# A change to a kernel

A Trainium2 kernel in Tile for eight cores. Each change is traced through the code before it is run; then its result is given, and at the end why.

## The inputs

From the reference program:

~~~python
D_MODEL = 1024
BATCH = 1
SEQ = 256
DEPTH = 2
DEC_BATCH = 1
DEC_SEQ = 256
PAST_LEN = 128
HEAD_DIM = 64
N_HEADS_A = 8
N_KV_A = 2
N_HEADS_B = 8
N_KV_B = 2
WIDTH_A = N_HEADS_A * HEAD_DIM
WIDTH_B = N_HEADS_B * HEAD_DIM
KVW_A = N_KV_A * HEAD_DIM
KVW_B = N_KV_B * HEAD_DIM
MIX_WIDTH = WIDTH_A + WIDTH_B
IN_WIDTH = WIDTH_A + 2 * KVW_A + WIDTH_B + 2 * KVW_B
Q_BLOCK = 128
BAND_BLOCK = 128
WINDOW = 128
ROPE_THETA = 10000.0
GRID_W = 64
D_FF = 2816
CONV_W = 3
D_PLE = 256
NORM_EPS = 1e-5
QK_EPS = 1e-6
ALPHA = (2 * DEPTH) ** 0.25
BETA = (8 * DEPTH) ** -0.25
kernel_name = 'hymba_axial_window_sink_encoder'
F32 = jnp.float32
_drawn_inputs = setup_float32
def setup_float32(seed: int = 0) -> dict:
    key = jax.random.key(0)
    ks = jax.random.split(key, 24)
    nrm = lambda k, shp, s: jax.random.normal(k, shp, F32) * s
    return {
        'x_prompt': nrm(ks[0], (BATCH, SEQ, D_MODEL), 1.0),
        'x_sample': nrm(ks[1], (DEC_BATCH, DEC_SEQ, D_MODEL), 1.0),
        'p_prompt': nrm(ks[2], (DEPTH, BATCH, SEQ, D_PLE), 1.0),
        'p_sample': nrm(ks[3], (DEPTH, DEC_BATCH, DEC_SEQ, D_PLE), 1.0),
        'ln0_g': 1.0 + nrm(ks[4], (D_MODEL,), 0.02),
        'ln0_b': nrm(ks[5], (D_MODEL,), 0.02),
        'w_in': nrm(ks[6], (DEPTH, D_MODEL, IN_WIDTH), D_MODEL ** -0.5),
        'q_norm': 1.0 + nrm(ks[7], (DEPTH, HEAD_DIM), 0.02),
        'k_norm': 1.0 + nrm(ks[8], (DEPTH, HEAD_DIM), 0.02),
        'sink': nrm(ks[9], (DEPTH, N_HEADS_B), 1.0),
        'out_norm_a': 1.0 + nrm(ks[10], (DEPTH, WIDTH_A), 0.02),
        'out_norm_b': 1.0 + nrm(ks[11], (DEPTH, WIDTH_B), 0.02),
        'w_out': nrm(ks[12], (DEPTH, MIX_WIDTH, D_MODEL), BETA * MIX_WIDTH ** -0.5),
        'ln1_g': 1.0 + nrm(ks[13], (DEPTH, D_MODEL), 0.02),
        'ln1_b': nrm(ks[14], (DEPTH, D_MODEL), 0.02),
        'w_up': nrm(ks[15], (DEPTH, D_MODEL, 2 * D_FF), D_MODEL ** -0.5),
        'conv_w': nrm(ks[16], (DEPTH, CONV_W, D_FF), CONV_W ** -0.5),
        'conv_b': nrm(ks[17], (DEPTH, D_FF), 0.01),
        'w_down': nrm(ks[18], (DEPTH, D_FF, D_MODEL), BETA * D_FF ** -0.5),
        'ln2_g': 1.0 + nrm(ks[19], (DEPTH, D_MODEL), 0.02),
        'ln2_b': nrm(ks[20], (DEPTH, D_MODEL), 0.02),
        'w_ple': nrm(ks[21], (DEPTH, D_PLE, D_MODEL), BETA * D_PLE ** -0.5),
        'w_ple_gate': nrm(ks[22], (DEPTH, D_MODEL, D_MODEL), D_MODEL ** -0.5),
        'b_ple_gate': nrm(ks[23], (DEPTH, D_MODEL), 0.01),
    }
def setup_float32(seed=0):
    import zlib
    import numpy as np
    out = dict(_drawn_inputs(seed))
    spreads = {}
    factors = {'q_norm': 8.0,
     'k_norm': 8.0,
     'sink': 8.0,
     'out_norm_a': 6.965,
     'out_norm_b': 7.031,
     'conv_b': 8.0,
     'b_ple_gate': 8.0}
    for name, (base, spread) in spreads.items():
        noise = np.random.default_rng([zlib.crc32(name.encode()), seed]).standard_normal(out[name].shape)
        drawn = base * np.exp(spread * noise) if base else spread * noise
        out[name] = __import__('jax').numpy.asarray(drawn.astype(out[name].dtype))
    for name, factor in factors.items():
        out[name] = (out[name] * factor).astype(out[name].dtype)
    return out
def setup_inputs():
    return {k: jnp.asarray(v).astype(jnp.bfloat16) for k, v in setup_float32(0).items()}
~~~

## The kernel

This version passes the check below. Parts that the changes do not touch are left out, as marked.

~~~python
import math
import numpy as np
import ml_dtypes
from concourse import mybir, bass
F32 = mybir.dt.float32
BF = mybir.dt.bfloat16
H = mybir.dt.float16
AF = mybir.ActivationFunctionType
ALU = mybir.AluOpType
ET = mybir.EngineType
D, S, FF = 1024, 256, 2816
FC = FF // 8
ALPHA = 4.0 ** 0.25
NEG = -1e30
EPS = 1e-5
QKE = 1e-6
ALL8 = ("core_a", "core_b", "hbm")
def input_shard_spec():
    return {
        "w_in": (None, None, "core_a"),
        "conv_w": (None, None, ALL8),
        "conv_b": (None, ALL8),
        "w_down": (None, ALL8, None),
    }
# ... lines 25 to 65 left out
def kernel(tc, ins, outs):
    nc = tc.nc
    PE, DVE, ACT, POOL, SP = nc.tensor, nc.vector, nc.scalar, nc.gpsimd, nc.sync
    t_fix, t_typ = _tables()
    d_fix = nc.inline_tensor(t_fix, name="c_fix")
    d_typ = nc.inline_tensor(t_typ, name="c_typ")
    def mm(out, l, r, start, stop):
        return PE.matmul(out, lhsT=l, rhs=r, start=start, stop=stop)
    with tc.tile_pool(name="const", bufs=1) as cp, tc.tile_pool(name="w", bufs=1) as wp, \
            tc.tile_pool(name="exch", bufs=1) as ep, tc.tile_pool(name="act", bufs=1) as ap, \
            tc.tile_pool(name="psum", bufs=8, space=bass.MemoryType.PSUM) as pp, \
            tc.manual_schedule(engines={ET.PE, ET.DVE, ET.Activation, ET.Pool}):
        def ps(shape, dt=F32):
            return pp.tile(shape, dt, name="ps", tag="ps")
        def T(shape, dt, name, bufs=1, tag=None):
            return ap.tile(shape, dt, name=name, bufs=bufs, tag=tag or name)
        def F1(shape, name):
            full = ap.tile([128, 512], F32, name=name, tag="f2k", bufs=7)
            return full[0:shape[0]]
        o_all = ep.tile([128, 8, 64], H, name="o_all")
        xt_all = [ep.tile([128, 2, 8, 4, 64], H, name=f"xt_all{i}") for i in range(2)]
        acc = ep.tile([128, 8, 512], H, name="acc")
        fin = [xt_all[0][:, i].bitcast(BF).rearrange("p r k t -> p r (k t)") for i in range(2)]
        x_tok = T([128, 4, 1024], BF, "x_tok", tag="b8b")
        xin = (ins["x_prompt"], ins["x_sample"])
        win = [wp.tile([128, 8, 256], BF, name=f"win{l}") for l in range(2)]
        wo_ = wp.tile([128, 8, 1024], BF, name="wo")
        wo = [wo_, wo_]
        whl = wp.tile([128, 8, 512], H, name="whl", tag="wd1")
        whi, wlo = whl[:, :, 0:256], whl[:, :, 256:512]
        wg = wp.tile([128, 8, 1024], BF, name="wg")
        wpl = wp.tile([128, 2, 1024], BF, name="wpl")
        wu = [wp.tile([128, 8, 2 * FC], BF, name="wu0"), None]
        wd = [wp.tile([128, 3, 1024], BF, name="wd0"), None]
# ... lines 100 to 102 left out
        fix = cp.tile([128, 641], F32, name="fix")
        rows0 = cp.tile([16, 128], BF, name="rows0")
# ... lines 105 to 111 left out
        identf, pair, npair = (fix[:, 257 + i * 128:257 + (i + 1) * 128] for i in range(3))
        chain = []
        depth = [5]
        def load(out, in_):
            i = SP.dma_start(out=out, in_=in_)
            if len(chain) >= depth[0]:
                tc.add_manual_dep(
                    i.ins, chain[-depth[0]].ins.name,
                    mybir.DependencyInfo(mybir.DependencyClass.Sync, mybir.DependencyReason.DATA),
                    reason="load pacing",
                )
            chain.append(i)
        def kview(name, l):
            return ins[name][l].rearrange("(k p) n -> p k n", p=128)
        def load_in(l, ld):
            w = kview("w_in", l)
            ld(win[l][:, :, 0:128], w[:, :, bass.ds(sub * 128, 128)])
            for j in range(2):
                ld(win[l][:, :, 128 + j * 64:192 + j * 64], w[:, :, bass.ds((sub // 2) * 64 + 512 + j * 128, 64)])
        def load_rows(t, name, l):
            w = kview(name, l)
            for i in range(w.shape[1]):
                load(t[:, i, :], w[:, i, :])
        def load_up(l):
            if l == 1:
                wu[1] = wp.tile([128, 8, 2 * FC], BF, name="wu1")
            w = kview("w_up", l)
            for c0, n in ((0, 176), (176, 176)):
                for gv in range(2):
                    load(wu[l][:, :, gv * FC + c0:gv * FC + c0 + n], w[:, :, bass.ds(pid * FC + gv * FF + c0, n)])
        def load_down(l):
            if l == 1:
                wd[1] = wp.tile([128, 3, 1024], BF, name="wd1", tag="wd1")
            for k in range(3):
                n = 128 if k < 2 else 96
                load(wd[l][0:n, k, :], ins["w_down"][l][k * 128:k * 128 + n, :])
        def load_gate(l):
            load_rows(wg, "w_ple_gate", l)
            load_rows(wpl, "w_ple", l)
        def plain(out, in_):
            SP.dma_start(out=out, in_=in_)
        def x_load(a):
            SP.dma_start(out=x_tok[:, a, :], in_=xin[a // 2][0, (a % 2) * 128:(a % 2) * 128 + 128, :])
# ... lines 155 to 157 left out
        tt = cp.tile([128, 528], F32, name="tt")
        SP.dma_start(out=tt[:], in_=d_typ[bass.ds(typ, 1)].rearrange("a p c -> (a p) c"))
        SP.dma_start(out=fix[:, 64:641], in_=d_fix[:, 64:641])
# ... lines 161 to 164 left out
        gqk = cp.tile([128, 2, 2, 64], BF, name="gqk")
# ... lines 166 to 168 left out
        snk = cp.tile([128, 2, 2], BF, name="snk")
        for l in range(2):
            SP.dma_start(out=snk[:, l, :], in_=ins["sink"][l:l + 1, bass.ds(sub * 2, 2)].to_broadcast([128, 2]))
        rows = cp.tile([80, 128], BF, name="rows")
        x_own2 = T([128, 2, 512], BF, "x_own2", 7, tag="f2k")
        vb = cp.tile([128, 10, 512], BF, name="vb")
        bg = cp.tile([2, 2, 512], BF, name="bg")
        crow = cp.tile([8, FC], BF, name="crow")
# ... lines 177 to 180 left out
        for s in range(2):
            for h in range(2):
                SP.dma_start(out=x_own2[h * 64:(h + 1) * 64, s, :], in_=xin[s][0, bass.ds(sub * 64, 64), h * 512:(h + 1) * 512])
        for i in range(0, 8, 2):
            load(wo_[:, i:i + 2, :], kview("w_out", 0)[:, i:i + 2, :])
        SP.dma_start(out=rows[64:72, :], in_=ins["out_norm_a"][:].rearrange("l (k p) -> (l k) p", p=128))
        SP.dma_start(out=rows[72:80, :], in_=ins["out_norm_b"][:].rearrange("l (k p) -> (l k) p", p=128))
        for i, nm in enumerate(("ln1_g", "ln1_b", "ln2_g", "ln2_b")):
            SP.dma_start(out=rows[i * 16:(i + 1) * 16, :], in_=ins[nm][:].rearrange("l (k p) -> (l k) p", p=128))
        SP.dma_start(out=bg[:], in_=ins["b_ple_gate"][:].rearrange("l (q f) -> q l f", q=2))
        for l in range(2):
            SP.dma_start(out=crow[l * 4:l * 4 + 3, :], in_=ins["conv_w"][l])
            SP.dma_start(out=crow[l * 4 + 3:l * 4 + 4, :], in_=ins["conv_b"][l:l + 1, :])
        for s, nm in enumerate(("p_prompt", "p_sample")):
            for l in range(2):
                SP.dma_start(out=p_in2[l * 64:l * 64 + 64, s, :], in_=ins[nm][l, 0, bass.ds(sub * 64, 64), :])
        load_up(0)
        load_gate(0)
        load_down(0)
        depth[0] = 2
        for i, nm in ((2, "ln1_g"), (4, "ln1_b"), (6, "ln2_g"), (8, "ln2_b")):
            for h in range(2):
                load(vb[h * 64:(h + 1) * 64, i:i + 2, :], ins[nm][:, h * 512:(h + 1) * 512].unsqueeze(0).to_broadcast([64, 2, 512]))
        load_in(1, load)
        nhalf = cp.tile([128, 6], F32, name="nhalf")
        DVE.memset(nhalf[:], -0.5)
        ACT.preload_act_table_set("exp_and_others")
        identb = cp.tile([128, 128], BF, name="identb")
        DVE.tensor_copy(identb[:], ident)
        t = ps([128, 16], BF)
        PE.transpose(t[:], rows0[:], identb[0:16, 0:16])
        gbT = cp.tile([128, 8, 2], BF, name="gbT")
        DVE.tensor_copy(gbT[:].rearrange("p k g -> p g k"), t[:].rearrange("p (g k) -> p g k", g=2))
        g0 = cp.tile([128, 8], F32, name="g0")
        DVE.tensor_copy(g0[:], t[:, 0:8])
        c12 = cp.tile([2, 256], F32, name="c12")
        gT = cp.tile([128, 80], F32, name="gT")
        tab = cp.tile([128, 2, 2, 2, 3, 64], F32, name="tab")
        gm = cp.tile([128, 2, 2, 2, 64], F32, name="gm")
        snf = cp.tile([128, 2, 2], F32, name="snf")
        ccol = cp.tile([128, 3, 8], F32, name="ccol")
        pT = cp.tile([128, 2, 128], BF, name="pT")
        nsnk = cp.tile([128, 2, 2], F32, name="nsnk")
        epsr = cp.tile([1, 130], F32, name="epsr")
# ... lines 225 to 227 left out
        def tables(l):
            for w in range(2):
                POOL.tensor_scalar(gm[:, l, w, 0, :], in0=gqk[:, l, w, :], scalar1=1.0, scalar2=isA, op0=ALU.subtract, op1=ALU.mult)
                POOL.tensor_scalar(gm[:, l, w, 0, :], in0=gm[:, l, w, 0, :], scalar1=1.0, scalar2=(1.0, 8.0)[w], op0=ALU.add, op1=ALU.mult)
                POOL.tensor_copy(
# ... lines 233 to 235 left out
                for c in range(2):
# ... lines 237 to 239 left out
                    POOL.tensor_tensor(o, in0=i0, in1=i1, op=ALU.mult)
        def make_gT():
            t = ps([128, 80], BF)
            PE.transpose(t[:], rows[:], identb[0:80, 0:80])
            ACT.activation(gT[:], t[:], AF.Copy)
        def consts_b():
# ... lines 246 to 251 left out
            DVE.tensor_scalar(p_in[:], in0=p_in2[:, 0, :], scalar1=isA, scalar2=None, op0=ALU.mult)
            DVE.scalar_tensor_tensor(p_in[:], in0=p_in2[:, 1, :], scalar=isB, in1=p_in[:], op0=ALU.mult, op1=ALU.add)
            t = ps([128, 2, 128], BF)
            for k in range(2):
                PE.transpose(t[:, k, :], p_in[:, k * 128:(k + 1) * 128], identb[:])
            ACT.activation(pT[:], t[:], AF.Copy)
        def warm(n):
            t = ps([128, 512])
            for _ in range(n):
                mm(t[:], ident, cb[:, 0:512], True, True)
        outs_all = [x[:] for x in (o_all, xt_all[0], xt_all[1], acc)]
        with tc.collective(replica_groups=[list(range(8))], shared_outs=outs_all, sems=20) as cc:
            def sem(l, i):
                return cc.sems[l * 9 + i]
            def stat_tile():
                t = ps([128, 2])
                mm(t[:], epsr[:, 0:128], epsr[:, 128:130], True, False)
                return t
            def half(dst, st, i, **kw):
                c = slice(i * 256, i * 256 + 256)
                DVE.scalar_tensor_tensor(dst[:, c], accum_out=st[:, i, 0:1], op1=ALU.add, **{k: (v[:, c] if k in ("in0", "in1") else v) for k, v in kw.items()})
                junk = T([128, 256], H, "junk", 2)
                ACT.activation(junk[:], dst[:, c], AF.Square, accum_out=st[:, i, 1:2])
            def normalise(h, st, t, xn, w=4):
                mm(t[:], npair, st[:, 0], False, False)
                mm(t[:], npair, st[:, 1], False, True)
                if w:
                    warm(w)
                va = T([128, 4], F32, "va")
                DVE.tensor_copy(va[:, 0:2], t[:])
                DVE.scalar_tensor_tensor(va[:, 2:3], in0=va[:, 0:1], scalar=va[:, 0:1], in1=va[:, 1:2], op0=ALU.mult, op1=ALU.add)
                DVE.tensor_scalar(va[:, 2:3], in0=va[:, 2:3], scalar1=-1.0, scalar2=EPS, op0=ALU.mult, op1=ALU.max)
                POOL.tensor_tensor(va[:, 3:4], in0=va[:, 2:3], in1=nhalf[:, 0:1], op=ALU.pow)
                DVE.tensor_scalar(xn[:], in0=h[:], scalar1=va[:, 0:1], scalar2=va[:, 3:4], op0=ALU.add, op1=ALU.mult)
            def gather(xn, gi, l, slot, sm):
                t = ps([128, 4, 128], H)
                xs = T([128, 2, 4, 64], H, "xs")
                dst = xt_all[slot]
                for c in range(4):
                    PE.transpose(t[:, c, :], xn[:, c * 128:(c + 1) * 128], ident)
                for pc, h in ((0, 0), (0, 1), (1, 0), (1, 1)):
                    for c in range(2):
                        kb = h * 4 + pc * 2 + c
                        gc, bc = (gT[:, i * 16 + l * 8 + kb:i * 16 + l * 8 + kb + 1] for i in (gi, gi + 1))
                        o, i = xs[:, pc, h * 2 + c, :], t[:, pc * 2 + c, h * 64:(h + 1) * 64]
                        if (pc, h) == (1, 1):
                            ACT.activation(o, i, AF.Identity, scale=gc, bias=bc)
                        else:
                            DVE.tensor_scalar(o, in0=i, scalar1=gc, scalar2=bc, op0=ALU.mult, op1=ALU.add)
                for pc in range(2):
                    cc.remote_dma_broadcast_einops(
                        dst[:, pc].rearrange("p r k t -> p r (k t)"), xs[:, pc].rearrange("p k t -> p (k t)"),
                        remote_sem=sm[pc], repeat="R p f -> S p R f")
                return xs
            def resid(xn, vi):
                xa = T([128, 512], F32, "xa")
                DVE.scalar_tensor_tensor(xa[:], in0=xn[:], scalar=ALPHA, in1=vb[:, vi, :], op0=ALU.mult, op1=ALU.mult)
                DVE.scalar_tensor_tensor(xa[:], in0=vb[:, vi + 2 if vi else 1, :], scalar=ALPHA, in1=xa[:], op0=ALU.mult, op1=ALU.add)
                return xa
            def arrived(slot, sm):
                for pc in range(2):
                    cc.wait_inc(sm[pc], 16, acquire=[xt_all[slot][:, pc]])
            KB = [((kb % 4) // 2, (kb // 4) * 2 + kb % 2) for kb in range(8)]
            KORD = [0, 1, 4, 5, 2, 3, 6, 7]
            xT = wp.tile([128, 8, 2, S], BF, name="xT", tag="wu1")
# ... lines 317 to 320 left out
            st3 = T([128, 4, 2], F32, "st3")
            row2 = T([128, 4, 128], F32, "row2", 7, tag="f2k")[0:2]
            ed = T([128, 2, 2, 3], F32, "ed")
            def intake(a):
                t = ps([128, 8, 128], BF)
                for k in range(8):
                    PE.transpose(t[:, k, :], x_tok[:, a, k * 128:(k + 1) * 128], identb[:])
                o = xT[:, :, a // 2, (a % 2) * 128:(a % 2) * 128 + 128]
                if a % 2 == 0:
                    ACT.activation(o, t[:], AF.Copy)
                else:
                    DVE.tensor_copy(o, t[:])
            def bnst(a):
                for j in range(2):
                    DVE.bn_stats(bn[:, a, j, :], x_tok[:, a, j * 512:(j + 1) * 512])
                DVE.bn_aggr(mv[:, a, :], bn[:, a].rearrange("p j n -> p (j n)"))
            def stats(s):
                m = mv[:, 2 * s:2 * s + 2, :]
                DVE.tensor_scalar(sd2[:, s], in0=m[:, :, 1], scalar1=EPS, scalar2=None, op0=ALU.add)
                POOL.tensor_tensor(rstd[:, s], in0=sd2[:, s], in1=nhalf[:, 0:2], op=ALU.pow)
                DVE.tensor_scalar(st3[:, 2 * s:2 * s + 2, 0], in0=m[:, :, 0], scalar1=-1.0, scalar2=None, op0=ALU.mult)
                DVE.tensor_tensor(ed[:, s], in0=e3, in1=sd2[:, s].unsqueeze(2).to_broadcast([128, 2, 3]), op=ALU.mult)
                DVE.tensor_tensor(st3[:, 2 * s:2 * s + 2, 1], in0=sd2[:, s], in1=rstd[:, s], op=ALU.mult)
            def stats_row(s):
                t = ps([2, 2, 128])
                for a in range(2):
                    mm(t[:, a, :], st3[:, 2 * s + a, :], identf, True, True)
                ACT.activation(row2[:, 2 * s:2 * s + 2, :], t[:], AF.Copy)
            pz = {}
            def proj0():
                for s in range(2):
                    pz[s] = ps([128, 2, 256])
                for w, n in ((whi, 256), (wlo, 192)):
                    for kb in range(8):
                        for s in range(2):
                            for a in range(2):
                                mm(pz[s][:, a, 0:n], xT[:, kb, s, a * 128:(a + 1) * 128], w[:, kb, 0:n], w is whi and kb == 0 and a == 0, w is wlo and kb == 7 and a == 1)
                        if w is whi and kb == 7:
                            stats_row(0)
                            stats_row(1)
                        if w is wlo and kb == 5:
                            proj0b(0)
                            proj0b(1)
            def proj0b(s):
                for a in range(2):
                    mm(pz[s][:, a, :], row2[:, 2 * s + a, :], c12[:], False, False)
            def proj1(s):
                t = pz[s] = ps([128, 2, 256])
                for a in range(2):
                    for i, kb in enumerate(KORD):
                        pc, c = KB[kb]
                        r0 = 4 * s + 2 * a
                        for r in range(2):
                            mm(t[r * 64:(r + 1) * 64, a, :], xt_all[1][:, pc, r0 + r, c, :], win[1][:, kb, :], i == 0, i == 7)
            intake(0)
            bnst(0)
            intake(1)
            bnst(1)
            intake(2)
            intake(3)
            sq3 = F1([128, 512], "sq3").bitcast(H)
            a3 = T([128, 2], F32, "a3")
            ACT.activation(sq3, x_tok[:, 3, :], AF.Square, scale=1.0 / 32, accum_out=a3[:, 1:2])
            sq4 = F1([128, 512], "sq4").bitcast(H)
            ACT.activation(sq4, x_tok[:, 3, :], AF.Identity, scale=1.0 / 1024, accum_out=mv[:, 3, 0:1])
            bnst(2)
            stats(0)
            DVE.scalar_tensor_tensor(mv[:, 3, 1:2], in0=mv[:, 3, 0:1], scalar=mv[:, 3, 0:1], in1=a3[:, 1:2], op0=ALU.mult, op1=ALU.subtract)
            DVE.tensor_scalar(mv[:, 3, 1:2], in0=mv[:, 3, 1:2], scalar1=-1.0, scalar2=0.0, op0=ALU.mult, op1=ALU.max)
            stats(1)
            tables(0)
            POOL.tensor_scalar(snf[:], in0=snk[:], scalar1=isB, scalar2=negA, op0=ALU.mult, op1=ALU.add)
            POOL.tensor_scalar(nsnk[:], in0=snf[:], scalar1=-1.0, scalar2=None, op0=ALU.mult)
            for kb in range(8):
                ACT.activation(whi[:, kb, :], win[0][:, kb, :], AF.Copy, scale=g0[:, kb:kb + 1])
                DVE.scalar_tensor_tensor(wlo[:, kb, :], in0=win[0][:, kb, :], scalar=g0[:, kb:kb + 1], in1=whi[:, kb, :], op0=ALU.mult, op1=ALU.subtract)
            t = ps([2, 256])
            for kb in range(8):
                mm(t[:], gbT[:, kb, :], win[0][:, kb, :], kb == 0, kb == 7)
            ACT.activation(c12[0:2, :], t[:], AF.Copy)
            proj0()
            st = T([128, 2, 2], F32, "st")
            h0 = F1([128, 512], "h0")
            h0b = F1([128, 512], "h0b")
            xn0 = T([128, 512], F32, "xn0", 7, tag="f2k")
            DVE.tensor_scalar(h0b[:], in0=x_own2[:, 1, :], scalar1=isB, scalar2=None, op0=ALU.mult)
            tst = stat_tile()
            for i in range(2):
                half(h0, st, i, in0=x_own2[:, 0, :], scalar=isA, in1=h0b, op0=ALU.mult)
            st_0, h_0 = st, h0
            xa = None
            for l in range(2):
                qkT = T([128, 2, 2, S], H, "qkT")
                v_sb = T([128, 2, 2, 64], H, "v_sb")
                t1s, rss, sqs = {}, {}, {}
                pairs = "p a (i two) -> p a i two"
                def rope_a(s):
                    z = pz[s]
                    sq = T([128, 2, 192], F32, "sq", 2)
                    ACT.activation(sq[:], z[:, :, 0:192], AF.Square)
                    sqs[s] = sq
                def rope_a2(s):
                    z, sq = pz[s], sqs[s]
                    ss = T([128, 2, 3], F32, "ss", 2)
                    DVE.tensor_reduce(out=ss[:], in_=sq[:].rearrange("p a (h d) -> p a h d", h=3), axis=mybir.AxisListType.X, op=ALU.add)
                    DVE.scalar_tensor_tensor(ss[:], in0=ss[:], scalar=isA, in1=ed[:, s] if l == 0 else e3, op0=ALU.mult, op1=ALU.add)
                    rs = rss[s] = T([128, 2, 3], F32, "rs", 2)
                    POOL.tensor_tensor(rs[:].rearrange("p a h -> p (a h)"), in0=ss[:].rearrange("p a h -> p (a h)"), in1=nhalf[:, 0:6], op=ALU.pow)
                    t1 = t1s[s] = T([128, 2, 192], F32, "t1", 2)
                    DVE.tensor_tensor(t1[:], in0=z[:, :, 0:192], in1=tab[:, l, 0].rearrange("p a h d -> p a (h d)"), op=ALU.mult)
                def v_out(s):
                    for a in range(2):
                        ACT.activation(v_sb[:, s, a, :], pz[s][:, a, 192:256], AF.Copy, scale=rstd[:, s, a:a + 1] if l == 0 else 1.0)
                def rope_b(s):
                    z, t1 = pz[s], t1s[s]
                    t2 = T([128, 2, 192], F32, "t2")
                    DVE.tensor_tensor(
                        t2[:].rearrange(pairs, two=2), in0=z[:, :, 0:192].rearrange(pairs, two=2)[:, :, :, ::-1],
                        in1=tab[:, l, 1].rearrange("p a h (i two) -> p a (h i) two", two=2), op=ALU.mult)
                    DVE.tensor_tensor(t1[:], in0=t1[:], in1=t2[:], op=ALU.add)
                def rope_c(s):
                    t1, rs = t1s[s], rss[s]
                    qkr = T([128, 2, 4, 64], H, "qkr", 2)
                    t1v = t1[:].rearrange("p a (h d) -> p a h d", h=3)
                    DVE.tensor_tensor(
                        qkr[:, :, 0:2, :], in0=t1v[:, :, 0:2, :],
                        in1=rs[:, :, 0:2].unsqueeze(3).to_broadcast([128, 2, 2, 64]), op=ALU.mult)
                    DVE.tensor_tensor(
                        qkr[:, :, 2:4, :], in0=t1v[:, :, 2:3, :].to_broadcast([128, 2, 2, 64]),
                        in1=rs[:, :, 2:3].unsqueeze(3).to_broadcast([128, 2, 2, 64]), op=ALU.mult)
                    t = ps([128, 2, 2, 128], H)
                    for j in range(2):
                        for a in range(2):
                            PE.transpose(t[:, j, a, :], qkr[:, a, 2 * j:2 * j + 2, :].rearrange("p h d -> p (h d)"), ident)
                    o = qkT[:, :, s, :].rearrange("p j (a t) -> p j a t", a=2)
                    if s == 0:
                        ACT.activation(o, t[:], AF.Copy)
                    else:
                        DVE.tensor_copy(o, t[:])
                o_send = T([128, 8, 64], H, "o_send")
                scp, Ps, dens, ess, nms, PTs = {}, {}, {}, {}, {}, {}
                def masks(s):
                    for j in range(2):
                        scp[s, j] = ps([128, 2, S])
                        mm(scp[s, j][:], identb[:], mask, True, False)
                def scores(s):
                    for j in range(2):
                        for a in range(2):
                            mm(scp[s, j][:, a, :], qkT[j * 64:(j + 1) * 64, 0, s, a * 128:(a + 1) * 128], qkT[j * 64:(j + 1) * 64, 1, s, :], False, a == 1)
                def rowmax(s, j):
                    mx = T([128, 2], F32, "mx", 4)
                    DVE.tensor_reduce(out=mx[:], in_=scp[s, j][:], axis=mybir.AxisListType.X, op=ALU.max)
                    nms[s, j] = T([128, 2], F32, "nmx", 4)
                    DVE.tensor_scalar(nms[s, j][:], in0=mx[:], scalar1=-1.0, scalar2=nsnk[:, l, j:j + 1], op0=ALU.mult, op1=ALU.min)
                def expo(s, j):
                    P = Ps[s, j] = T([128, 2, S], H, "P", 4)
                    den = dens[s, j] = T([128, 2], F32, "den", 4)
                    es = ess[s, j] = T([128, 2], F32, "es", 4)
                    for a in range(2):
                        ACT.activation(P[:, a, :], scp[s, j][:, a, :], AF.Exp, bias=nms[s, j][:, a:a + 1], accum_out=den[:, a:a + 1])
                    ACT.activation(es[:], nms[s, j][:], AF.Exp, bias=snf[:, l, j:j + 1])
                def norm_p(s, j):
                    P, den, es = Ps[s, j], dens[s, j], ess[s, j]
                    DVE.tensor_tensor(den[:], in0=den[:], in1=es[:], op=ALU.add)
                    DVE.reciprocal(den[:], den[:])
                    for a in range(2):
                        DVE.tensor_scalar(P[:, a, :], in0=P[:, a, :], scalar1=den[:, a:a + 1], scalar2=None, op0=ALU.mult)
                def ptr(s, j):
                    P = Ps[s, j]
                    t = ps([128, 2, 2, 128], H)
                    for k in range(2):
                        for a in range(2):
                            PE.transpose(t[:, k, a, :], P[:, a, k * 128:(k + 1) * 128], ident)
                    PTs[s, j] = T([128, 2, 2, 128], H, "PT", 4)
                    DVE.tensor_copy(PTs[s, j][:], t[:])
                pos = {}
                def pv(s, j):
                    if j == 0:
                        pos[s] = ps([128, 256])
                    po = pos[s]
                    for k in range(2):
                        mm(po[j * 64:(j + 1) * 64, :], v_sb[:, s, k, :], PTs[s, j][:, k, :, :].rearrange("p a t -> p (a t)"), k == 0, k == 1)
                    if j == 1:
                        ACT.activation(o_send[:, s * 4:s * 4 + 4, :].rearrange("p r t -> p (r t)"), po[:], AF.Copy)
                if l == 1:
                    proj1(0)
                    proj1(1)
                masks(0)
                masks(1)
                rope_a(0)
                rope_a2(0)
                rope_a(1)
                rope_b(0)
                v_out(0)
                rope_c(0)
                scores(0)
                rope_a2(1)
                v_out(1)
                rowmax(0, 0)
                expo(0, 0)
                rowmax(0, 1)
                expo(0, 1)
                rope_b(1)
                rope_c(1)
                scores(1)
                norm_p(0, 0)
                ptr(0, 0)
                rowmax(1, 0)
                expo(1, 0)
                norm_p(0, 1)
                ptr(0, 1)
                pv(0, 0)
                rowmax(1, 1)
                expo(1, 1)
                pv(0, 1)
                if l == 0:
                    make_gT()
                    normalise(h_0, st_0, tst, xn0, 0)
                norm_p(1, 0)
                ptr(1, 0)
                pv(1, 0)
                norm_p(1, 1)
                ptr(1, 1)
                pv(1, 1)
                cc.remote_dma_broadcast_einops(o_all[:], o_send[:], remote_sem=sem(l, 0), rearrange="R p S f -> S p R f")
                if l == 0:
                    xa = resid(xn0, 0)
                warm(5)
                cc.wait_inc(sem(l, 0), 16, acquire=[o_all[:]])
                sqo = T([128, 8, 64], H, "sqo")
# ... lines 551 to 553 left out
                for ab in range(2):
                    DVE.tensor_tensor(og[:, ab * 4:ab * 4 + 4, :], in0=o_all[:, ab * 4:ab * 4 + 4, :],
                                      in1=gsl[:, ab, :].unsqueeze(2).to_broadcast([128, 4, 64]), op=ALU.mult)
                pm = [ps([128, 512]) for _ in range(2)]
                pr = ps([128, 2])
                def oproj(ab):
                    for k in range(4):
                        kb = ab * 4 + k
                        for h in range(2):
                            mm(pm[ab][h * 64:(h + 1) * 64, :], og[:, kb, :], wo[l][:, kb, h * 512:(h + 1) * 512], k == 0, k == 3)
                oproj(0)
                for ab in range(2):
                    for k in range(4):
                        for h in range(2):
                            mm(pr[h * 64:(h + 1) * 64, ab:ab + 1], sqo[:, ab * 4 + k, :], o512, k == 0, k == 3)
                oproj(1)
                rr = T([128, 2], F32, "rr")
                DVE.tensor_scalar(rr[:], in0=pr[:], scalar1=EPS, scalar2=None, op0=ALU.add)
                POOL.tensor_tensor(rr[:], in0=rr[:], in1=nhalf[:, 0:2], op=ALU.pow)
                h1 = T([128, 512], F32, "h1")
                st = T([128, 2, 2], F32, "st")
                tst = stat_tile()
                warm(3)
                DVE.scalar_tensor_tensor(xa[:], in0=pm[0][:], scalar=rr[:, 0:1], in1=xa[:], op0=ALU.mult, op1=ALU.add)
                for i in range(2):
                    half(h1, st, i, in0=pm[1], scalar=rr[:, 1:2], in1=xa, op0=ALU.mult)
                xn = T([128, 512], H, "xn")
                normalise(h1, st, tst, xn)
                sm = (sem(l, 1), sem(l, 2))
                xs = gather(xn, 0, l, 0, sm)
                if l == 0:
                    consts_b()
                xa = resid(xn, 2 + l)
                arrived(0, sm)
                if l == 0:
                    load_up(1)
                    load_rows(wo[1], "w_out", 1)
                pg = ps([128, 512])
                for h in range(2):
                    mm(pg[h * 64:(h + 1) * 64, :], sel[:, h * 64:(h + 1) * 64], bg[:, l, :], True, False)
                for kb in KORD:
                    pc, c = KB[kb]
                    for h in range(2):
                        mm(pg[h * 64:(h + 1) * 64, :], xs[:, pc, c, :], wg[:, kb, h * 512:(h + 1) * 512], False, kb == 7)
                pl = ps([128, 512])
                for k in range(2):
                    for h in range(2):
# ... lines 601 to 610 left out
                def up(ft, gv):
                    n = 128 if ft < 2 else 96
                    pt = pts[ft, gv] = ps([128, 2, S])
                    for i, kb in enumerate(KORD):
                        pc, c = KB[kb]
                        mm(pt[:n].rearrange("p s (r t) -> p (s r) t", r=4), wu[l][:, kb, gv * FC + ft * 128:gv * FC + ft * 128 + n], xt_all[0][:, pc, :, c, :], i == 0, i == 7)
                def cA(ft):
                    n = 128 if ft < 2 else 96
                    a = aa[ft] = F1([n, 512], "a")
                    ACT.activation(a.rearrange("p (s t) -> p s t", s=2), pts[ft, 0][:n], AF.Identity, scale=ccol[0:n, ft, l * 4 + 1:l * 4 + 2], bias=ccol[0:n, ft, l * 4 + 3:l * 4 + 4])
                def cC(ft):
                    n = 128 if ft < 2 else 96
                    g = pts[ft, 0][:n]
                    a3 = aa[ft].rearrange("p (s t) -> p s t", s=2)
                    DVE.scalar_tensor_tensor(a3[:, :, 1:S], in0=g[:, :, 0:S - 1], scalar=ccol[0:n, ft, l * 4:l * 4 + 1], in1=a3[:, :, 1:S], op0=ALU.mult, op1=ALU.add)
                    DVE.scalar_tensor_tensor(a3[:, :, 0:S - 1], in0=g[:, :, 1:S], scalar=ccol[0:n, ft, l * 4 + 2:l * 4 + 3], in1=a3[:, :, 0:S - 1], op0=ALU.mult, op1=ALU.add)
                def cS(ft):
                    n = 128 if ft < 2 else 96
                    w_ = ww[ft] = F1([n, 512], "w_")
                    ACT.activation(w_, aa[ft], AF.Square, scale=math.sqrt(0.044715))
                def cM(ft):
                    DVE.scalar_tensor_tensor(ww[ft], in0=ww[ft], scalar=1.0, in1=aa[ft], op0=ALU.add, op1=ALU.mult)
                def cT(ft):
                    ACT.activation(ww[ft], ww[ft], AF.Tanh, scale=math.sqrt(2.0 / math.pi))
                def cH(ft):
                    DVE.tensor_scalar(ww[ft], in0=ww[ft], scalar1=1.0, scalar2=0.5, op0=ALU.add, op1=ALU.mult)
                    POOL.tensor_tensor(aa[ft], in0=aa[ft], in1=ww[ft], op=ALU.mult)
                def cU(ft):
                    n = 128 if ft < 2 else 96
                    DVE.tensor_tensor(u[:n, ft, :], in0=aa[ft], in1=pts[ft, 1][:n].rearrange("p s t -> p (s t)"), op=ALU.mult)
# ... lines 641 to 646 left out
                for i0 in (0, 2):
# ... lines 648 to 651 left out
                    for ft, i, hf in order:
                        n = 128 if ft < 2 else 96
                        if ft == 0:
                            pd[i, hf] = ps([128, 512])
                        mm(pd[i, hf][:], u[:n, ft, i::4], wd[l][:n, ft, hf * 512:(hf + 1) * 512], ft == 0, ft == 2)
                    for i in (i0, i0 + 1):
                        ACT.activation(part[:, i, 0:512], pd[i, 0][:], AF.Copy)
                        DVE.tensor_copy(part[:, i, 512:1024], pd[i, 1][:])
                        cc.remote_dma_broadcast_einops(
# ... lines 661 to 663 left out
                if l == 0:
                    tables(1)
                warm(8)
                for i in range(4):
                    cc.wait_inc(sem(l, 3 + i), 16, acquire=[acc[:]])
                if l == 0:
                    load_down(1)
                t = ps([128, 512])
                for r in range(8):
                    mm(t[:], place, acc[:, r, :], r == 0, r == 7)
                h2 = T([128, 512], F32, "h1")
                st = T([128, 2, 2], F32, "st")
                tst = stat_tile()
                warm(3)
                for i in range(2):
                    half(h2, st, i, in0=t, scalar=1.0, in1=xb, op0=ALU.mult)
                xn = T([128, 512], H, "xn") if l == 0 else T([128, 512], F32, "xnf", 7, tag="f2k")
                normalise(h2, st, tst, xn)
                sm = (sem(l, 7), sem(l, 8))
                if l == 0:
                    gather(xn, 2, 0, 1, sm)
                    warm(8)
                    xa = resid(xn, 6)
                    arrived(1, sm)
                else:
                    xf = T([128, 512], BF, "xf")
                    for pc in range(2):
                        c = slice(pc * 256, pc * 256 + 256)
                        DVE.tensor_tensor(xn[:, c], in0=xn[:, c], in1=vb[:, 7, c], op=ALU.mult)
                        DVE.tensor_tensor(xf[:, c], in0=xn[:, c], in1=vb[:, 9, c], op=ALU.add)
                        cc.remote_dma_broadcast_einops(fin[pc], xf[:, c], remote_sem=sm[pc], repeat="R p f -> S p R f")
                    for pc in range(2):
                        cc.wait_inc(sm[pc], 16, acquire=[fin[pc]])
            for pc in range(2):
                for h in range(2):
                    for s in range(2):
                        (SP if s else ACT).dma_start(
                            out=outs[s][0, :, h * 512 + pc * 256:h * 512 + pc * 256 + 256].rearrange("(r j) f -> j r f", r=4),
                            in_=fin[pc][h * 64:(h + 1) * 64, s * 4:s * 4 + 4, :],
                        )
~~~

## The check

Each version is built for the chip and then run in the instruction-level simulator with its race detector on. The run must end, and the outputs must be finite and agree with the reference within bounds. A version can fail by a data race, a semaphore race, a deadlock, NaN or inf, wrong values, a read of memory that it has not written, or a refusal by the build. The simulator fills memory that was never written with NaN and refuses most reads of bytes that still belong to an earlier tile. Tile gives a tile its slot at its first write; tiles of one tag take their slots in the order in which the code first writes them, while other ready work may be reordered; a deadlock over slots is found when the kernel is built. The race detector takes semaphore waits and drains, with what follows from them, as order. Queue order serves between TensorE's matmuls and transposes, except in the row-tile case below; on another engine it does not order a compute instruction's write after an earlier compute instruction's read, whatever the distance. It also counts as data races, when nothing orders them, two engines on one PSUM bank and 32-partition quadrant, reads included; two matmuls from different row tiles of one tiling mode into one bank and quadrant; and two Pool instructions in which different Q7 cores both read or both write the same 16 partitions, the cores being counted from each operand's start partition. A wait on an engine's compute instruction covers its earlier compute instructions. Most reads of SBUF or PSUM bytes last written under another tensor's name are refused, padding included.

## Change 1, to the kernel above

~~~diff
--- before.py
+++ after.py
@@ -204,6 +204,8 @@
         load_in(1, load)
         nhalf = cp.tile([128, 6], F32, name="nhalf")
         DVE.memset(nhalf[:], -0.5)
+        mcol = cp.tile([128, 1], BF, name="mcol")
+        DVE.memset(mcol[:], 1.0 / 1024)
         ACT.preload_act_table_set("exp_and_others")
         identb = cp.tile([128, 128], BF, name="identb")
         DVE.tensor_copy(identb[:], ident)
@@ -272,17 +274,20 @@
                 DVE.scalar_tensor_tensor(dst[:, c], accum_out=st[:, i, 0:1], op1=ALU.add, **{k: (v[:, c] if k in ("in0", "in1") else v) for k, v in kw.items()})
                 junk = T([128, 256], H, "junk", 2)
                 ACT.activation(junk[:], dst[:, c], AF.Square, accum_out=st[:, i, 1:2])
-            def normalise(h, st, t, xn, w=4):
-                mm(t[:], npair, st[:, 0], False, False)
-                mm(t[:], npair, st[:, 1], False, True)
+            def normalise(h, st, t, xn, w=4, sums=True):
+                if sums:
+                    mm(t[:], npair, st[:, 0], False, False)
+                    mm(t[:], npair, st[:, 1], False, True)
                 if w:
                     warm(w)
                 va = T([128, 4], F32, "va")
-                DVE.tensor_copy(va[:, 0:2], t[:])
-                DVE.scalar_tensor_tensor(va[:, 2:3], in0=va[:, 0:1], scalar=va[:, 0:1], in1=va[:, 1:2], op0=ALU.mult, op1=ALU.add)
+                DVE.tensor_copy(va[:, 0:1], t[:, 0:1])
+                DVE.scalar_tensor_tensor(va[:, 2:3], in0=va[:, 0:1], scalar=va[:, 0:1], in1=t[:, 1:2], op0=ALU.mult, op1=ALU.add)
                 DVE.tensor_scalar(va[:, 2:3], in0=va[:, 2:3], scalar1=-1.0, scalar2=EPS, op0=ALU.mult, op1=ALU.max)
                 POOL.tensor_tensor(va[:, 3:4], in0=va[:, 2:3], in1=nhalf[:, 0:1], op=ALU.pow)
-                DVE.tensor_scalar(xn[:], in0=h[:], scalar1=va[:, 0:1], scalar2=va[:, 3:4], op0=ALU.add, op1=ALU.mult)
+                for i in range(2):
+                    c = slice(i * 256, i * 256 + 256)
+                    DVE.tensor_scalar(xn[:, c], in0=h[:, c], scalar1=va[:, 0:1], scalar2=va[:, 3:4], op0=ALU.add, op1=ALU.mult)
             def gather(xn, gi, l, slot, sm):
                 t = ps([128, 4, 128], H)
                 xs = T([128, 2, 4, 64], H, "xs")
@@ -340,6 +345,7 @@
                 POOL.tensor_tensor(rstd[:, s], in0=sd2[:, s], in1=nhalf[:, 0:2], op=ALU.pow)
                 DVE.tensor_scalar(st3[:, 2 * s:2 * s + 2, 0], in0=m[:, :, 0], scalar1=-1.0, scalar2=None, op0=ALU.mult)
                 DVE.tensor_tensor(ed[:, s], in0=e3, in1=sd2[:, s].unsqueeze(2).to_broadcast([128, 2, 3]), op=ALU.mult)
+            def stats_b(s):
                 DVE.tensor_tensor(st3[:, 2 * s:2 * s + 2, 1], in0=sd2[:, s], in1=rstd[:, s], op=ALU.mult)
             def stats_row(s):
                 t = ps([2, 2, 128])
@@ -359,6 +365,8 @@
                             stats_row(0)
                             stats_row(1)
                         if w is wlo and kb == 5:
+                            mm(tst[:], npair, st[:, 0], False, False)
+                            mm(tst[:], npair, st[:, 1], False, True)
                             proj0b(0)
                             proj0b(1)
             def proj0b(s):
@@ -381,10 +389,12 @@
             sq3 = F1([128, 512], "sq3").bitcast(H)
             a3 = T([128, 2], F32, "a3")
             ACT.activation(sq3, x_tok[:, 3, :], AF.Square, scale=1.0 / 32, accum_out=a3[:, 1:2])
-            sq4 = F1([128, 512], "sq4").bitcast(H)
-            ACT.activation(sq4, x_tok[:, 3, :], AF.Identity, scale=1.0 / 1024, accum_out=mv[:, 3, 0:1])
+            tmu = ps([128, 2])
+            for kb in range(8):
+                mm(tmu[:, 0:1], xT[:, kb, 1, 128:256], mcol[:], kb == 0, kb == 7)
             bnst(2)
             stats(0)
+            DVE.tensor_copy(mv[:, 3, 0:1], tmu[:, 0:1])
             DVE.scalar_tensor_tensor(mv[:, 3, 1:2], in0=mv[:, 3, 0:1], scalar=mv[:, 3, 0:1], in1=a3[:, 1:2], op0=ALU.mult, op1=ALU.subtract)
             DVE.tensor_scalar(mv[:, 3, 1:2], in0=mv[:, 3, 1:2], scalar1=-1.0, scalar2=0.0, op0=ALU.mult, op1=ALU.max)
             stats(1)
@@ -393,12 +403,13 @@
             POOL.tensor_scalar(nsnk[:], in0=snf[:], scalar1=-1.0, scalar2=None, op0=ALU.mult)
             for kb in range(8):
                 ACT.activation(whi[:, kb, :], win[0][:, kb, :], AF.Copy, scale=g0[:, kb:kb + 1])
+                if kb in (2, 4):
+                    stats_b(kb // 2 - 1)
                 DVE.scalar_tensor_tensor(wlo[:, kb, :], in0=win[0][:, kb, :], scalar=g0[:, kb:kb + 1], in1=whi[:, kb, :], op0=ALU.mult, op1=ALU.subtract)
             t = ps([2, 256])
             for kb in range(8):
                 mm(t[:], gbT[:, kb, :], win[0][:, kb, :], kb == 0, kb == 7)
             ACT.activation(c12[0:2, :], t[:], AF.Copy)
-            proj0()
             st = T([128, 2, 2], F32, "st")
             h0 = F1([128, 512], "h0")
             h0b = F1([128, 512], "h0b")
@@ -407,12 +418,14 @@
             tst = stat_tile()
             for i in range(2):
                 half(h0, st, i, in0=x_own2[:, 0, :], scalar=isA, in1=h0b, op0=ALU.mult)
-            st_0, h_0 = st, h0
+            proj0()
+            make_gT()
+            normalise(h0, st, tst, xn0, 0, False)
             xa = None
             for l in range(2):
                 qkT = T([128, 2, 2, S], H, "qkT")
                 v_sb = T([128, 2, 2, 64], H, "v_sb")
-                t1s, rss, sqs = {}, {}, {}
+                t1s, rss, sqs, qks = {}, {}, {}, {}
                 pairs = "p a (i two) -> p a i two"
                 def rope_a(s):
                     z = pz[s]
@@ -426,6 +439,8 @@
                     DVE.scalar_tensor_tensor(ss[:], in0=ss[:], scalar=isA, in1=ed[:, s] if l == 0 else e3, op0=ALU.mult, op1=ALU.add)
                     rs = rss[s] = T([128, 2, 3], F32, "rs", 2)
                     POOL.tensor_tensor(rs[:].rearrange("p a h -> p (a h)"), in0=ss[:].rearrange("p a h -> p (a h)"), in1=nhalf[:, 0:6], op=ALU.pow)
+                def rope_t1(s):
+                    z = pz[s]
                     t1 = t1s[s] = T([128, 2, 192], F32, "t1", 2)
                     DVE.tensor_tensor(t1[:], in0=z[:, :, 0:192], in1=tab[:, l, 0].rearrange("p a h d -> p a (h d)"), op=ALU.mult)
                 def v_out(s):
@@ -437,10 +452,10 @@
                     DVE.tensor_tensor(
                         t2[:].rearrange(pairs, two=2), in0=z[:, :, 0:192].rearrange(pairs, two=2)[:, :, :, ::-1],
                         in1=tab[:, l, 1].rearrange("p a h (i two) -> p a (h i) two", two=2), op=ALU.mult)
-                    DVE.tensor_tensor(t1[:], in0=t1[:], in1=t2[:], op=ALU.add)
+                    (DVE if s == 0 else POOL).tensor_tensor(t1[:], in0=t1[:], in1=t2[:], op=ALU.add)
                 def rope_c(s):
                     t1, rs = t1s[s], rss[s]
-                    qkr = T([128, 2, 4, 64], H, "qkr", 2)
+                    qkr = qks[s] = T([128, 2, 4, 64], H, "qkr", 2)
                     t1v = t1[:].rearrange("p a (h d) -> p a h d", h=3)
                     DVE.tensor_tensor(
                         qkr[:, :, 0:2, :], in0=t1v[:, :, 0:2, :],
@@ -448,6 +463,8 @@
                     DVE.tensor_tensor(
                         qkr[:, :, 2:4, :], in0=t1v[:, :, 2:3, :].to_broadcast([128, 2, 2, 64]),
                         in1=rs[:, :, 2:3].unsqueeze(3).to_broadcast([128, 2, 2, 64]), op=ALU.mult)
+                def rope_d(s):
+                    qkr = qks[s]
                     t = ps([128, 2, 2, 128], H)
                     for j in range(2):
                         for a in range(2):
@@ -492,7 +509,10 @@
                         for a in range(2):
                             PE.transpose(t[:, k, a, :], P[:, a, k * 128:(k + 1) * 128], ident)
                     PTs[s, j] = T([128, 2, 2, 128], H, "PT", 4)
-                    DVE.tensor_copy(PTs[s, j][:], t[:])
+                    if s == 0 or j == 1:
+                        ACT.activation(PTs[s, j][:], t[:], AF.Copy)
+                    else:
+                        DVE.tensor_copy(PTs[s, j][:], t[:])
                 pos = {}
                 def pv(s, j):
                     if j == 0:
@@ -508,39 +528,45 @@
                 masks(0)
                 masks(1)
                 rope_a(0)
+                rope_a(1)
                 rope_a2(0)
-                rope_a(1)
+                rope_t1(0)
+                rope_a2(1)
                 rope_b(0)
                 v_out(0)
                 rope_c(0)
+                rope_d(0)
+                v_out(1)
                 scores(0)
-                rope_a2(1)
-                v_out(1)
+                rope_t1(1)
+                rope_b(1)
+                warm(2)
                 rowmax(0, 0)
                 expo(0, 0)
                 rowmax(0, 1)
                 expo(0, 1)
-                rope_b(1)
                 rope_c(1)
+                norm_p(0, 0)
+                rope_d(1)
                 scores(1)
-                norm_p(0, 0)
                 ptr(0, 0)
+                warm(2)
+                norm_p(0, 1)
                 rowmax(1, 0)
                 expo(1, 0)
-                norm_p(0, 1)
                 ptr(0, 1)
                 pv(0, 0)
+                warm(2)
                 rowmax(1, 1)
                 expo(1, 1)
                 pv(0, 1)
-                if l == 0:
-                    make_gT()
-                    normalise(h_0, st_0, tst, xn0, 0)
                 norm_p(1, 0)
                 ptr(1, 0)
+                warm(2)
+                norm_p(1, 1)
                 pv(1, 0)
-                norm_p(1, 1)
                 ptr(1, 1)
+                warm(1)
                 pv(1, 1)
                 cc.remote_dma_broadcast_einops(o_all[:], o_send[:], remote_sem=sem(l, 0), rearrange="R p S f -> S p R f")
                 if l == 0:
@@ -573,7 +599,7 @@
                 h1 = T([128, 512], F32, "h1")
                 st = T([128, 2, 2], F32, "st")
                 tst = stat_tile()
-                warm(3)
+                warm(6)
                 DVE.scalar_tensor_tensor(xa[:], in0=pm[0][:], scalar=rr[:, 0:1], in1=xa[:], op0=ALU.mult, op1=ALU.add)
                 for i in range(2):
                     half(h1, st, i, in0=pm[1], scalar=rr[:, 1:2], in1=xa, op0=ALU.mult)
@@ -674,10 +700,10 @@
                 h2 = T([128, 512], F32, "h1")
                 st = T([128, 2, 2], F32, "st")
                 tst = stat_tile()
-                warm(3)
+                warm(5)
                 for i in range(2):
                     half(h2, st, i, in0=t, scalar=1.0, in1=xb, op0=ALU.mult)
-                xn = T([128, 512], H, "xn") if l == 0 else T([128, 512], F32, "xnf", 7, tag="f2k")
+                xn = T([128, 512], H, "xn")
                 normalise(h2, st, tst, xn)
                 sm = (sem(l, 7), sem(l, 8))
                 if l == 0:
@@ -694,10 +720,9 @@
                         cc.remote_dma_broadcast_einops(fin[pc], xf[:, c], remote_sem=sm[pc], repeat="R p f -> S p R f")
                     for pc in range(2):
                         cc.wait_inc(sm[pc], 16, acquire=[fin[pc]])
-            for pc in range(2):
-                for h in range(2):
-                    for s in range(2):
-                        (SP if s else ACT).dma_start(
-                            out=outs[s][0, :, h * 512 + pc * 256:h * 512 + pc * 256 + 256].rearrange("(r j) f -> j r f", r=4),
-                            in_=fin[pc][h * 64:(h + 1) * 64, s * 4:s * 4 + 4, :],
-                        )
+                        for h in range(2):
+                            for s in range(2):
+                                (SP if s else ACT).dma_start(
+                                    out=outs[s][0, :, h * 512 + pc * 256:h * 512 + pc * 256 + 256].rearrange("(r j) f -> j r f", r=4),
+                                    in_=fin[pc][h * 64:(h + 1) * 64, s * 4:s * 4 + 4, :],
+                                )
~~~

### Trace

1. Hunks in order.
- `mcol` [128,1] BF in pool `const`, DVE memset to 1/1024.
- `normalise` gets `sums`; `va[:, 1:2]` is no longer filled, `t[:, 1:2]` is read from PSUM instead; the last op runs in two 256-column halves.
- `stats` loses its last line to `stats_b`, called inside the `whi`/`wlo` loop.
- `proj0` gains the two `npair` matmuls on `tst`.
- `sq4` (tag `f2k`) goes; `tmu` (tag `ps`) and eight matmuls replace it, then a DVE copy into `mv[:, 3, 0:1]`.
- `proj0()` moves behind `half(h0...)`; `make_gT` and the first `normalise` follow it.
- rope is split into `rope_t1` and `rope_d`; the `t1` add for s=1 moves to Pool.
- three `PT` copies move to ACT; attention is reordered, with extra `warm` tiles.
- warm counts change; the last `xn` becomes fp16 under tag `xn`; output DMAs move behind each wait.

2. `tmu`: is the value right? `mm(tmu[:, 0:1], xT[:, kb, 1, 128:256], mcol[:], kb == 0, kb == 7)` has K=128 channels, M=128 tokens and N=1. `intake(3)` writes `xT[:, :, 1, 128:256]` by `DVE.tensor_copy(o, t[:])`, covering all eight kb. kb=0 starts, kb=3 adds, kb=7 stops. 1/1024 is a power of two, exact in bf16, so the sum is the mean of tokens 384 to 511, the number that ACT's accumulator gave. Only column 0 is read, and it is written. The copy precedes the two ops that read `mv[:, 3, 0:1]` and also `stats(1)`. `stats(0)` reads only rows 0 and 1. `a3[:, 1:2]` still comes from `sq3`. The memory and dtype are legal: TensorE writes fp32 PSUM and DVE reads it.

3. `stats_b`: called at kb=2 with argument 0 and at kb=4 with argument 1. These fill `st3[:, 0:2, 1]` and `st3[:, 2:4, 1]` from `sd2` and `rstd`, both set in `stats`. The first reader is `stats_row` inside `proj0`, traced after the loop. Both columns are written by then.

4. `proj0` and the names `st`, `tst`: are they bound? `proj0` assigns neither, so it reads the enclosing variables at call time. `st = T(...)` and `tst = stat_tile()` now stand above `proj0()`, and the later rebinding in the layer loop comes after its only call. `half` fills `st[:, i, 0:1]` (DVE) and `st[:, i, 1:2]` (ACT) for i=0,1, so all of `st` is written.
The accumulation is `mm(t[:], epsr..., True, False)`, then two with start False, the last with stop True. The PSUM page of the Trainium skill says that `first_mm` clears bits only in its own 2 KiB bank and written quadrants. Tiles of tag `ps` have separate banks, so the starts of `pz` and `stats_row` in between cannot clear the bits of `tst`. `normalise(h0, st, tst, xn0, 0, False)` then skips exactly those two matmuls; no sum is doubled or lost. `epsr` is made on lines ahead of all this; its fill is among lines left out, as it was for the old call.

5. Can the new order around `proj0` block? DVE: `wlo` loop, `h0b`, two halves. ACT: `whi`, `c12`, two squares, then `row2`. PE: `stat_tile`, `whi` products, `stats_row`, `wlo` products, the `tst` sums, `proj0b`. The sums wait on the DVE halves and ACT squares, whose data come only from `x_own2`, `isA`, `isB` and `h0b`; no PE work of `proj0` stands behind them. `proj0b` needs `row2`, from ACT after PE's `stats_row`, and `c12`, from ACT before `proj0`. The chain runs one way. `make_gT` needs the `rows` DMAs, which wait on no compute printed here: late perhaps, not circular.
Slots of `ps`: c12's `t`, `tst`, `pz[0]`, `pz[1]` and two `stats_row` tiles make 6, `make_gT` 7. `masks` wants four more beside `pz`; `tst` is released by the two DVE reads in `normalise`, which precede every rope op on DVE, and the `gT` tile by one ACT copy. PE can wait for those.
Up to the first `normalise`, `f2k` now sees `x_own2`, `sq3`, `h0b`, `h0`, `row2`, `xn0` as printed, six against 7, one fewer than before; any left-out user keeps its count.

6. `normalise`: `scalar_tensor_tensor(va[:, 2:3], in0=va[:, 0:1], scalar=va[:, 0:1], in1=t[:, 1:2])` has one PSUM tensor, and the Trainium skill allows at most one to VectorE. `va[:, 1:2]` is unwritten and unread: later reads name columns 0, 2 and 3. The halves 0:256 and 256:512 cover `xn`. `h0` is an AP already and takes `[:, c]`; `h1` is a tile and takes it as well.

7. Rope: `rope_a(0)`, `rope_a(1)` fill both `sq` slots; `rope_a2` fills `ss` and `rs`, two slots each. `rope_t1(0)` precedes `rope_b(0)`, and `rope_t1(1)` precedes `rope_b(1)`, so `t1s[s]` exists. For s=1, `POOL.tensor_tensor(t1[:], in0=t1[:], in1=t2[:])` is fp32 SBUF throughout, legal for GpSimd. Does DVE's `rope_c(1)` read `t1` too soon? It is a tracked dependency across engines, so it waits on Pool. `t2` has one slot; its next writer in layer 1 is made to wait for Pool's read by the release. Pool operands all start at partition 0, so each core keeps its own 16 partitions.
`rope_c` stores `qks[s]` before `rope_d` fetches it. `rope_d(0)` precedes `scores(0)`, and `rope_d(1)` precedes `scores(1)`.

8. Attention as a cycle hunt. ACT: expo(0,0), expo(0,1), PT(0,0), expo(1,0), PT(0,1), expo(1,1), o_send for s=0, PT(1,1), o_send for s=1. DVE: rowmax(0,0), rowmax(0,1), rope_c(1), norm_p(0,0), qkT copy for s=1, norm_p(0,1), rowmax(1,0), rowmax(1,1), norm_p(1,0), PT(1,0), norm_p(1,1). PE: scores(0), rope_d(1), scores(1), ptr(0,0), ptr(0,1), pv(0,0), pv(0,1), then s=1.
PT(0,0) on ACT waits for ptr(0,0) behind scores(1), which needs the qkT copy, which needs norm_p(0,0), which needs expo(0,0): earlier on ACT. expo(1,0) needs rowmax(1,0) behind norm_p(0,1), needing expo(0,1): earlier too. PT(1,1) needs norm_p(1,1), needing expo(1,1): earlier. No edge runs back.

9. PSUM peak there: two `pz` and four `scp` make 6, `rope_d(0)` 7, the following `warm(2)` 8 at most. Would the `pz[1]` slot be needed too soon? Not with a free pool: six plus one leaves room before `v_out(1)`. `rope_d(1)` comes after `rope_b(1)`, when both `pz` can go. Later `scp[0, *]` are freed by expo; `scp[1, *]`, `ptr`, `pos` and `warm` stay below 8. Row tiles: `scores` with j=0 and j=1 write separate `scp` tiles, so within a layer no bank receives two row tiles of that mode.

10. The ACT copies to `PTs` read fp16 PSUM into fp16 SBUF, legal for ScalarE. `PT` keeps 4 slots. Each `pv(s, j)` still follows `ptr(s, j)`, and `o_send` is complete before its broadcast.

11. Final `xn` in fp16: `normalise` yields values of order one; multiplying by `vb[:, 7, c]` in place rounds to 11 significant bits, finer than the bf16 `xf` that follows. The single `xn` slot was last read in layer 1 by the transposes in `gather` and by `resid(xn, 3)`, all before.

12. Output DMAs: both broadcasts are issued first; then for pc=0 `wait_inc(sm[0], 16, acquire=[fin[0]])` and four stores from `fin[0]`; then pc=1. Semaphores are 16 and 17 of 20, each used once. Each store reads only the half just acquired; `fin[1]` is a different slice of `xt_all[0]`, so the second arrival overwrites nothing being read. The 2·2·2 stores cover the same output ranges as before.

13. `mcol` costs one small padded slot; `sq4` and `xnf` shared a tag, so no other space grows. `st_0` and `h_0` have no reader left in the printed lines.

14. Weighing: no fault was found. The riskiest new access is the sum on `tst` inside `proj0`, closed by `tst = stat_tile()` and both `half` calls standing before `proj0()`. Second is the early store from `fin[0]`, closed by the `wait_inc` just above it. Residual doubt lies in slot timing and unseen lines. The forecast is a pass.

Verdict before the run: it passes the check (chance of passing: 87 in 100).

### Result

The version passed the check.

## Why change 1 passed

A near version was refused by the build:

~~~text
ValueError: I-456: both tensor inputs of this Vector instruction are in PSUM, and the engine takes the second as zeros. Copy one of them to SBUF first
I-456 was traced at kernel.py:327
~~~

From that version to this one:

~~~diff
--- before.py
+++ after.py
@@ -283,5 +283,5 @@
                 va = T([128, 4], F32, "va")
                 DVE.tensor_copy(va[:, 0:1], t[:, 0:1])
-                DVE.scalar_tensor_tensor(va[:, 2:3], in0=t[:, 0:1], scalar=t[:, 0:1], in1=t[:, 1:2], op0=ALU.mult, op1=ALU.add)
+                DVE.scalar_tensor_tensor(va[:, 2:3], in0=va[:, 0:1], scalar=va[:, 0:1], in1=t[:, 1:2], op0=ALU.mult, op1=ALU.add)
                 DVE.tensor_scalar(va[:, 2:3], in0=va[:, 2:3], scalar1=-1.0, scalar2=EPS, op0=ALU.mult, op1=ALU.max)
                 POOL.tensor_tensor(va[:, 3:4], in0=va[:, 2:3], in1=nhalf[:, 0:1], op=ALU.pow)
~~~

The easiest place to break was `normalise`. Change 1 stops copying both sums out of PSUM and lets one instruction read `t[:, 1:2]` there directly.

The deciding rule is on the Trainium skill's PSUM page and in the message: a Vector instruction may take at most one tensor input from PSUM, and a second is read as zeros. The skill adds that pointer scalars do not count.

This version keeps to it. `DVE.tensor_copy(va[:, 0:1], t[:, 0:1])` brings the first sum to SBUF, and `in0=va[:, 0:1], scalar=va[:, 0:1], in1=t[:, 1:2]` leaves PSUM only one tensor operand.

The near version differs in that line alone: `in0=t[:, 0:1], scalar=t[:, 0:1], in1=t[:, 1:2]` puts both tensors in the `ps` tile. The build refused I-456 for that. The message prints no operands, but the differing line is the only one between the two versions.

By the skill a chip would report no error and lose the second sum (not run). The sign flip would then give minus the square of the first sum, and `op1=ALU.max` would replace it by `EPS`.

The old code was safe because `DVE.tensor_copy(va[:, 0:2], t[:])` moved both sums to SBUF first.

The trace in hindsight. The forecast was right. Step 6 decided it: it quotes the accepted line, counts one PSUM tensor, and applies the skill's limit, which is exactly what the near version broke.

Step 5 is false in its PE order, "wlo products, the `tst` sums, `proj0b`". The sums and `proj0b` sit under `kb == 5`, so the `wlo` products of kb 6 and 7, eight matmuls, come after them. Its finding of no cycle is unaffected. Step 2 miscounts when it speaks of two ops that read `mv[:, 3, 0:1]` ahead of `stats(1)`: only the `scalar_tensor_tensor` reads that column, and the `tensor_scalar` after it reads `mv[:, 3, 1:2]`. The order it relies on holds.

The pass settles the slot questions of steps 5 and 9 and the doubt about slot timing in step 14: a deadlock over slots is found when the kernel is built, and this one built and ran. Steps 4 and 5 leaned on left-out lines for the fill of `epsr` and for other users of `f2k`. Step 14 ranked the `tst` sums as the riskiest access, ahead of the operand rule.

To carry over. When a change drops a copy out of PSUM and lets a Vector instruction read the accumulator directly, count that instruction's tensor inputs in PSUM: one is allowed, and a pointer scalar does not count.
